# Keeping the scaled norm chunks of the last block's mixer and second FFN norms in PSUM, with deeper run-ahead, early Sqrt table loads and later statistics matmuls

A Trainium2 kernel in raw Bass, reviewed for correctness before it was run.

## The reference

~~~python
import math
import jax, jax.numpy as jnp
from jax import lax
import numpy as np
D_MODEL = 1024
BATCH = 1
SEQ = 256
DEPTH = 2
GRID_W = 64
CTX_LEN = 256
HEAD_DIM = 64
MIX_WIDTH = D_MODEL
FOURIER_GROUPS = 4
FOURIER_WIDTH = MIX_WIDTH // 4
FOURIER_GROUP_DIM = FOURIER_WIDTH // FOURIER_GROUPS
GQA_HEADS = (MIX_WIDTH // 2) // HEAD_DIM
GQA_KV_HEADS = GQA_HEADS // 4
NA_HEADS = (MIX_WIDTH // 4) // HEAD_DIM
NA_WIN_H = 8
NA_WIN_W = 16
Q_BLOCK = 128
ROPE_THETA = 10000.0
ROPE_PAIRS_PER_AXIS = HEAD_DIM // 4
D_FF = 256 * math.ceil(8 * D_MODEL / 3 / 256)
N_BRANCHES = 3
N_MOD = 9
EPS = 1e-6
GQA_Q_WIDTH = GQA_HEADS * HEAD_DIM
GQA_KV_WIDTH = GQA_KV_HEADS * HEAD_DIM
NA_WIDTH = NA_HEADS * HEAD_DIM
PROJ_SPLITS = tuple(int(v) for v in np.cumsum([FOURIER_WIDTH, GQA_Q_WIDTH, GQA_KV_WIDTH, GQA_KV_WIDTH, NA_WIDTH, NA_WIDTH, NA_WIDTH]))
IN_PROJ_WIDTH = PROJ_SPLITS[-1] + N_BRANCHES * D_MODEL
kernel_name = "hybrid_gated_mixer_dit_block"
def rms_norm(x, gain):
    xf = x.astype(jnp.float32)
    y = xf * lax.rsqrt(jnp.mean(xf * xf, axis=-1, keepdims=True) + EPS)
    return (y * gain.astype(jnp.float32)).astype(x.dtype)
def modulate(u, shift, scale):
    return u * (1 + scale) + shift
def swiglu(u, w_in, w_out):
    a, g = jnp.split(u @ w_in, 2, axis=-1)
    return (jax.nn.silu(g) * a) @ w_out
def heads(t, n):
    return t.reshape(t.shape[0], t.shape[1], n, HEAD_DIM)
def axial_rope_tables(seq_len):
    t = jnp.arange(seq_len)
    row = (t // GRID_W).astype(jnp.float32)
    col = (t % GRID_W).astype(jnp.float32)
    freqs = ROPE_THETA ** (-jnp.arange(ROPE_PAIRS_PER_AXIS, dtype=jnp.float32) / ROPE_PAIRS_PER_AXIS)
    ang = jnp.concatenate([row[:, None] * freqs, col[:, None] * freqs], axis=-1)
    return jnp.cos(ang), jnp.sin(ang)
def apply_rope(x, cos, sin):
    xf = x.astype(jnp.float32).reshape(*x.shape[:-1], HEAD_DIM // 2, 2)
    x0, x1 = xf[..., 0], xf[..., 1]
    c, s = cos[None, :, None, :], sin[None, :, None, :]
    out = jnp.stack([x0 * c - x1 * s, x0 * s + x1 * c], axis=-1)
    return out.reshape(x.shape).astype(x.dtype)
def fourier_mix(u):
    b, t, _ = u.shape
    ug = u.astype(jnp.float32).reshape(b, t, FOURIER_GROUPS, FOURIER_GROUP_DIM)
    y = jnp.fft.fft2(ug, axes=(1, 3), norm="ortho").real
    return y.reshape(b, t, FOURIER_WIDTH).astype(u.dtype)
def gqa_attend(q, k, v):
    b, t, h, hd = q.shape
    kvh = k.shape[2]
    qg = q.reshape(b, t, kvh, h // kvh, hd)
    s = jnp.einsum("btkgd,blkd->bkgtl", qg, k).astype(jnp.float32) * (hd ** -0.5)
    p = jax.nn.softmax(s, axis=-1).astype(v.dtype)
    o = jnp.einsum("bkgtl,blkd->btkgd", p, v)
    return o.reshape(b, t, h * hd)
def gqa_latent(q, k_all, v_all):
    b, s, h, hd = q.shape
    qb = jnp.moveaxis(q.reshape(b, s // Q_BLOCK, Q_BLOCK, h, hd), 1, 0)
    out = lax.map(lambda blk: gqa_attend(blk, k_all, v_all), qb)
    return jnp.moveaxis(out, 0, 1).reshape(b, s, h * hd)
def neighbourhood_attention(q, k, v, k_ctx, v_ctx, rpb):
    b, s, nh, hd = q.shape
    rows = s // GRID_W
    kh = min(NA_WIN_H, rows)
    qg = jnp.moveaxis(q.reshape(b, rows, GRID_W, nh, hd), 1, 0)
    kg = k.reshape(b, rows, GRID_W, nh, hd)
    vg = v.reshape(b, rows, GRID_W, nh, hd)
    col = jnp.arange(GRID_W)
    cs = jnp.clip(col - NA_WIN_W // 2, 0, GRID_W - NA_WIN_W)
    band = (col[None, :] >= cs[:, None]) & (col[None, :] < cs[:, None] + NA_WIN_W)
    dc = jnp.clip(col[None, :] - col[:, None], -(NA_WIN_W - 1), NA_WIN_W - 1) + NA_WIN_W - 1
    scale = hd ** -0.5
    def row_block(args):
        q_row, r = args
        rs = jnp.clip(r - kh // 2, 0, rows - kh)
        k_blk = lax.dynamic_slice_in_dim(kg, rs, kh, axis=1)
        v_blk = lax.dynamic_slice_in_dim(vg, rs, kh, axis=1)
        dr = rs + jnp.arange(kh) - r + NA_WIN_H - 1
        bias = rpb[:, dr[:, None, None], dc[None, :, :]]
        bias = jnp.transpose(bias, (0, 2, 1, 3)).astype(jnp.float32)
        s_loc = jnp.einsum("bqhd,bikhd->bhqik", q_row, k_blk).astype(jnp.float32) * scale + bias[None]
        s_loc = jnp.where(band[:, None, :], s_loc, -jnp.inf).reshape(b, nh, GRID_W, kh * GRID_W)
        s_ctx = jnp.einsum("bqhd,bjhd->bhqj", q_row, k_ctx).astype(jnp.float32) * scale
        p = jax.nn.softmax(jnp.concatenate([s_loc, s_ctx], axis=-1), axis=-1).astype(v.dtype)
        p_loc = p[..., : kh * GRID_W].reshape(b, nh, GRID_W, kh, GRID_W)
        p_ctx = p[..., kh * GRID_W:]
        return (jnp.einsum("bhqik,bikhd->bqhd", p_loc, v_blk)
                + jnp.einsum("bhqj,bjhd->bqhd", p_ctx, v_ctx))
    out = lax.map(row_block, (qg, jnp.arange(rows)))
    return jnp.moveaxis(out, 0, 1).reshape(b, s, nh * hd)
def gated_merge(gate_logits, y_f, y_g, y_n):
    g_f, g_g, g_n = jnp.split(jax.nn.sigmoid(gate_logits), N_BRANCHES, axis=-1)
    return g_f * y_f + g_g * y_g + g_n * y_n
def token_mixer(ux, uh, w_in, q_norm, k_norm, na_rpb, w_fourier, w_gqa_out, w_na_out, w_o, cos, sin, ctx_out):
    fx, gqx, gkx, gvx, nqx, nkx, nvx, gatex = jnp.split(ux @ w_in, PROJ_SPLITS, axis=-1)
    fh, gqh, gkh, gvh, nqh, nkh, nvh, gateh = jnp.split(uh @ w_in, PROJ_SPLITS, axis=-1)
    gk_h = rms_norm(heads(gkh, GQA_KV_HEADS), k_norm)
    gv_h = heads(gvh, GQA_KV_HEADS)
    nk_h = heads(nkh, NA_HEADS)
    nv_h = heads(nvh, NA_HEADS)
    y_f = fourier_mix(fx) @ w_fourier
    q = apply_rope(rms_norm(heads(gqx, GQA_HEADS), q_norm), cos, sin)
    k = apply_rope(rms_norm(heads(gkx, GQA_KV_HEADS), k_norm), cos, sin)
    v = heads(gvx, GQA_KV_HEADS)
    y_g = gqa_latent(q, jnp.concatenate([gk_h, k], axis=1), jnp.concatenate([gv_h, v], axis=1)) @ w_gqa_out
    y_n = neighbourhood_attention(heads(nqx, NA_HEADS), heads(nkx, NA_HEADS), heads(nvx, NA_HEADS), nk_h, nv_h, na_rpb) @ w_na_out
    yx = gated_merge(gatex, y_f, y_g, y_n) @ w_o
    if not ctx_out:
        return yx, None
    y_fh = fourier_mix(fh) @ w_fourier
    y_gh = gqa_attend(rms_norm(heads(gqh, GQA_HEADS), q_norm), gk_h, gv_h) @ w_gqa_out
    y_nh = gqa_attend(heads(nqh, NA_HEADS), nk_h, nv_h) @ w_na_out
    yh = gated_merge(gateh, y_fh, y_gh, y_nh) @ w_o
    return yx, yh
def setup_inputs(seed: int = 0) -> dict:
    key = jax.random.key(seed)
    ks = jax.random.split(key, 24)
    f32 = jnp.float32
    L, D = DEPTH, D_MODEL
    def w(k, shape, fan_in, gain=1.0):
        return (gain * fan_in ** -0.5) * jax.random.normal(k, shape, f32)
    def g(k, shape):
        return 1.0 + 0.02 * jax.random.normal(k, shape, f32)
    return {
        "x": jax.random.normal(ks[0], (BATCH, SEQ, D), f32),
        "c": jax.random.normal(ks[1], (BATCH, D), f32),
        "ctx": jax.random.normal(ks[2], (BATCH, CTX_LEN, D), f32),
        "c_ctx": jax.random.normal(ks[3], (D,), f32),
        "mod_w": w(ks[4], (L, D, N_MOD * D), D, 0.5),
        "mod_b": 0.01 * jax.random.normal(ks[5], (L, N_MOD * D), f32),
        "norm_ffn1": g(ks[6], (L, D)),
        "ffn1_w_in": w(ks[7], (L, D, 2 * D_FF), D),
        "ffn1_w_out": w(ks[8], (L, D_FF, D), D_FF),
        "norm_mix": g(ks[9], (L, D)),
        "w_in": w(ks[10], (L, D, IN_PROJ_WIDTH), D),
        "q_norm": g(ks[11], (L, HEAD_DIM)),
        "k_norm": g(ks[12], (L, HEAD_DIM)),
        "na_rpb": 0.1 * jax.random.normal(ks[13], (L, NA_HEADS, 2 * NA_WIN_H - 1, 2 * NA_WIN_W - 1), f32),
        "w_fourier": w(ks[14], (L, FOURIER_WIDTH, D), FOURIER_WIDTH),
        "w_gqa_out": w(ks[15], (L, GQA_Q_WIDTH, D), GQA_Q_WIDTH),
        "w_na_out": w(ks[16], (L, NA_WIDTH, D), NA_WIDTH),
        "w_o": w(ks[17], (L, D, D), D),
        "norm_ffn2": g(ks[18], (L, D)),
        "ffn2_w_in": w(ks[19], (L, D, 2 * D_FF), D),
        "ffn2_w_out": w(ks[20], (L, D_FF, D), D_FF),
        "final_norm": g(ks[21], (D,)),
    }
def reference(x, c, ctx, c_ctx, mod_w, mod_b, norm_ffn1, ffn1_w_in, ffn1_w_out, norm_mix, w_in, q_norm, k_norm, na_rpb, w_fourier, w_gqa_out, w_na_out, w_o, norm_ffn2, ffn2_w_in, ffn2_w_out, final_norm):
    cos, sin = axial_rope_tables(x.shape[1])
    h = ctx
    for l in range(DEPTH):
        last = l == DEPTH - 1
        mx = jnp.split((jax.nn.silu(c) @ mod_w[l] + mod_b[l])[:, None, :], N_MOD, axis=-1)
        mh = jnp.split((jax.nn.silu(c_ctx) @ mod_w[l] + mod_b[l])[None, None, :], N_MOD, axis=-1)
        x = x + 0.5 * mx[2] * swiglu(modulate(rms_norm(x, norm_ffn1[l]), mx[0], mx[1]), ffn1_w_in[l], ffn1_w_out[l])
        h = h + 0.5 * mh[2] * swiglu(modulate(rms_norm(h, norm_ffn1[l]), mh[0], mh[1]), ffn1_w_in[l], ffn1_w_out[l])
        ux = modulate(rms_norm(x, norm_mix[l]), mx[3], mx[4])
        uh = modulate(rms_norm(h, norm_mix[l]), mh[3], mh[4])
        yx, yh = token_mixer(ux, uh, w_in[l], q_norm[l], k_norm[l], na_rpb[l], w_fourier[l], w_gqa_out[l], w_na_out[l], w_o[l], cos, sin, not last)
        x = x + mx[5] * yx
        x = x + 0.5 * mx[8] * swiglu(modulate(rms_norm(x, norm_ffn2[l]), mx[6], mx[7]), ffn2_w_in[l], ffn2_w_out[l])
        if not last:
            h = h + mh[5] * yh
            h = h + 0.5 * mh[8] * swiglu(modulate(rms_norm(h, norm_ffn2[l]), mh[6], mh[7]), ffn2_w_in[l], ffn2_w_out[l])
    return rms_norm(x, final_norm)
_drawn_inputs = setup_inputs
def setup_inputs(seed=0):
    import zlib
    import numpy as np
    out = dict(_drawn_inputs(seed))
    spreads = {}
    factors = {'mod_b': 5.071,
     'norm_ffn1': 8.0,
     'norm_mix': 8.0,
     'q_norm': 8.0,
     'k_norm': 8.0,
     'na_rpb': 8.0,
     'norm_ffn2': 8.0,
     'final_norm': 2.756}
    for name, (base, spread) in spreads.items():
        noise = np.random.default_rng([zlib.crc32(name.encode()), seed]).standard_normal(out[name].shape)
        drawn = base * np.exp(spread * noise) if base else spread * noise
        out[name] = __import__('jax').numpy.asarray(drawn.astype(out[name].dtype))
    for name, factor in factors.items():
        out[name] = (out[name] * factor).astype(out[name].dtype)
    return out
~~~

## The kernel before

This version passed the check below.

Parts that the change does not touch are left out, as marked.

~~~python
from contextlib import ExitStack
import numpy as np
import concourse.bass as bass
from concourse import mybir
F32 = mybir.dt.float32
F32R = mybir.dt.float32r
ALU = mybir.AluOpType
ACT = mybir.ActivationFunctionType
AX_X = mybir.AxisListType.X
P = 128
D = 1024
DC = D // P
SEQ = 256
CTX = 256
TOK = SEQ + CTX
TT = SEQ // P
DEPTH = 2
GRID_W = 64
ROWS = SEQ // GRID_W
HD = 64
KV_HEADS = 2
GQA_CHUNKS = 4
NA_HEADS = 4
WIN_H, WIN_W = 8, 16
D_FF = 2816
FH = D_FF // P // 2
FW = 256
FG = 64
N_MOD = 9
MODC = N_MOD * DC
EPS = 1e-6
COL_F, COL_Q, COL_K, COL_V = 0, 256, 768, 896
COL_NQ, COL_NK, COL_NV, COL_GATE = 1024, 1280, 1536, 1792
MG = 512
MK = 4
MGC = MG // P
N_START = 4
RING = 4
LO_SPLIT = 4
U_GAP = 16
V_MODB, V_N1, V_NM, V_N2, V_FIN, V_C, V_CC, V_QN, V_KN, V_ROWS = 0, 72, 80, 88, 96, 104, 112, 120, 121, 122
class Phase:
    def __init__(self, plan, steps, kd, w=None):
        self.nu, self.steps, self.kd = len(kd), steps, kd
        self.w = w or [1] * len(kd)
        self.g0 = plan["g"]
        self.base = list(plan["loaded"])
# ... lines 48 to 58 left out
def build(nc, t, out):
    ctx = ExitStack()
    sem = {}
    def S(name):
        if name not in sem:
            sem[name] = ctx.enter_context(nc.semaphore(name))
        return sem[name]
    def place(st, name, shape, dt=F32):
        return st.enter_context(nc.sbuf_tensor(name, shape, dt))
    def sb(name, shape, dt=F32):
        return place(ctx, name, shape, dt)
    HEAD = ([("k", COL_K), ("q", 0)] + [("f", COL_F + P * c) for c in range(2)] + [("q", c) for c in range(1, GQA_CHUNKS)]
            + [("v", COL_V)] + [("nk", COL_NK + P * c) for c in range(2)] + [("nq", COL_NQ + P * c) for c in range(2)]
            + [("nv", COL_NV + P * c) for c in range(2)])
    QK = [0, 1, 4, 5, 6]
    ROWS_BANK = [0, 1, 2, 3, 5, 0, 1, 2]
    FILL0 = 8
    plan = {"g": 0, "loaded": [0] * RING}
    FFN_IN, FFN_OUT = [8, 8], [6, 5]
    phases = {}
    for l in range(DEPTH):
        for f in (1, 2):
            if f == 2:
                phases[l, "head"] = Phase(plan, 1, [8] * len(HEAD), [2 if kind == "q" else 1 for kind, _ in HEAD])
                phases[l, "gate"] = Phase(plan, DC, [8, 8, 8, 8], [1, 1, 1, 4])
                phases[l, "wo"] = Phase(plan, DC // 2, [8, 8])
# ... lines 85 to 94 left out
    def late_tokens(l):
        return SEQ if l == DEPTH - 1 else TOK
    def norm_tokens(k):
        return TOK if k < 5 else SEQ
    BG_PARTS = {(0, 1): {("in", 0): 5, ("out", 0): 4, ("in", 1): 5, ("out", 1): 2}, (0, 2): {("in", 0): 4, ("in", 1): 4},
                (1, 1): {("in", 0): 4, ("in", 1): 4}}
    BG_COUNT = {k: sum(v.values()) for k, v in BG_PARTS.items()}
    BG_BASE = {k: N_START + sum(BG_COUNT[o] for o in BG_COUNT if o < k) for k in BG_COUNT}
    START_GROUPS = (2, 0, 3, 1)
    N_COLS = N_MOD * D
    WIDE = 4 * MG
# ... lines 106 to 116 left out
    def wide_loads(G):
        return 16 * sum(len(wide_parts(wide_of(g)[0])) for g in range(N_START, G + 1))
    def wide_done(l, col):
        return N_START + -(-(l * N_COLS + col - N_START * MG) // WIDE)
# ... lines 121 to 134 left out
    for l in range(DEPTH):
        job0.append(job0[-1] + len(jobs(l)))
        z0.append(z0[-1] + (TT if l == DEPTH - 1 else 2 * TT))
    band = sb("band", [P, GRID_W])
# ... lines 139 to 149 left out
    rstd = sb("rstd", [P, TOK])
    tmp = sb("tmp", [P, 4, TOK])
    mod_part = sb("mod_part", [P, MG])
    ident = sb("ident", [P, P])
# ... lines 154 to 162 left out
    colG = sb("colG", [P, 6, 2, DC])
    eps_col = sb("eps_col", [P, 1])
    shift_sum = sb("shift_sum", [P, 2, 2])
    gq = sb("gq", [P, DEPTH])
    smax = sb("smax", [P, 2, 2])
    rsum = sb("rsum", [P, 2, 2])
    rstd_col = sb("rstd_col", [P, 2 * TOK // P])
    row_sq = sb("row_sq", [P, 2 * TT])
# ... lines 171 to 193 left out
    with ExitStack() as st:
# ... lines 195 to 199 left out
            Vn = place(st2, "Vn", [P, 4, 3 * P])
            bias = place(st2, "bias", [P, TT, NA_HEADS, SEQ])
            with ExitStack() as st3:
                probs = place(st3, "probs", [P, 2, 2, TOK])
                pT = place(st3, "pT", [P, 2, 4, SEQ])
            with ExitStack() as st3:
                dft_tok = place(st3, "dft_tok", [P, 2, TT, SEQ])
                dft_chan = place(st3, "dft_chan", [P, 2 * P])
                fT = place(st3, "fT", [P, 2, TOK])
                Zs = place(st3, "Zs", [P, 2, 4, 2 * P])
        with ExitStack() as st2:
            mg_hi = place(st2, "mg_hi", [P, DC, TOK], F32R)
            mg_lo = place(st2, "mg_lo", [P, DC, TOK], F32R)
            sig = place(st2, "sig", [P, 3, TOK])
    rope_cs = tmp[:, 3, :].rearrange("p (a t) -> p a t", a=2)
    vT = tmp[:, 0:3, :]
    def wo_bank(m):
        return 6 if m == 1 else 2 + m % 2
    def first_sig(j, n):
        return (sq[:, 0, 0:n], sq[:, 1, 0:n], root[:, 0:n])[j]
    def y_cols(d):
        return tmp[:].rearrange("p a (b n) -> p (a b) n", n=SEQ)[:, d, :].rearrange("p a n -> p (a n)")
    def head_sq(c, n):
        return (sq[:, 0, 0:n], sq[:, 1, 0:n], tmp[:, 2, 0:n])[c % 3]
    bank = ctx.enter_context(nc.psum_tensor("bank", [P, 8, 512], F32))
    vec_bank = bank[:, 4, 0:DEPTH * V_ROWS].rearrange("p (l r) -> p l r", l=DEPTH)
    START_BANKS = ((2, 0), (3, 3), (7, 7))
    def scaled_chunk(k, d, v):
        cols = slice(SEQ * v, SEQ * v + SEQ)
        return bank[:, START_BANKS[d][v], cols] if k == 0 and d < len(START_BANKS) else tmp[:, d % 3, cols]
    w_loaded = [S(f"w_loaded{i}") for i in range(RING)]
    mod_loaded = [S(f"mod_loaded{i}") for i in range(2)]
    first_loaded = [S(f"first_loaded{i}") for i in range(2 * N_START)]
    early_loaded = [S(f"early_loaded{i}") for i in range(RING)]
    rows_loaded = [S(f"rows_loaded{i}") for i in range(2)]
    vec_loaded = S("vec_loaded")
    ident_loaded = S("ident_loaded")
    const_loaded = S("const_loaded")
    def wait(eng, s, value):
        if not (isinstance(value, int) and value <= 0):
            eng.wait_ge(s, value)
    def turns(eng, n, body, peel=False):
        lo = int(peel)
        for q in range(lo):
            body(q)
        if n - lo > 1:
            with eng.Fori(lo, n) as i:
                body(i)
        elif n - lo == 1:
            body(lo)
    def bodies(eng, n, body, mods, peel=False):
        if mods:
            for i in range(n):
                body(i)
        else:
            turns(eng, n, body, peel)
    def finished(ph, j, c, i=0, per=0):
        return ph.at(j, c, i, per)[1] + 1
    def ffn_step(l, f, half):
        return ((2 * l + f - 1) * 2 + half) * FH
    def out_step(l, f, half=0):
        return DC + l * 5 * DC + {1: half * DC, 0: 2 * DC, 2: (3 + half) * DC}[f]
    def x_count(k):
        l, w = divmod(k - 1, 3)
        return out_step(l, (1, 0, 2)[w], 0 if w == 1 else 1)
    def norm_of(l, f):
        return 3 * l + {1: 0, 0: 1, 2: 2}[f]
    def phase_of(k):
        l, w = divmod(k, 3)
        return phases[((l, 1, "in", 0), (l, "head"), (l, 2, "in", 0))[w]]
    def bodies_of_mods(l, f, part, half):
        parts = BG_PARTS.get((l, f), {})
        if (part, half) not in parts:
            return None
        names = list(parts)
        first = BG_BASE[l, f] + sum(parts[o] for o in names[:names.index((part, half))])
        lead = 1 if part == "in" and half == 0 and norm_of(l, f) else 0
        return {lead + q: first + q for q in range(parts[part, half])}
    def mods_done(l, f):
        return N_START + sum(BG_COUNT[k] for k in BG_COUNT if k <= (l, f)) // (DC // 2)
    def sums_before(k):
        return DC * (k - 1) - max(k - 5, 0)
    def last_direct(k, m):
        return norm_tokens(k) == SEQ and isinstance(m, int) and m == DC - 1
    MEAN_AT = {2 * TOK: 1, TOK + SEQ: 2, 2 * SEQ: 1}
    SPREAD_AT = {2 * TOK: 3, TOK + SEQ: 4, 2 * SEQ: 4}
    def first_bank(k):
        l, w = divmod(k, 3)
        return 0 if w == 1 else 2 * (ffn_step(l, (1, 0, 2)[w], 0) % 2)
    def first_x(k):
        if norm_tokens(k) == SEQ:
            return u_hi, u_lo
        return (first_hi_m, first_lo_m) if k % 3 == 2 else (first_hi_f, first_lo_f)
    def first_operand(k, v, cols=slice(0, SEQ)):
        if v:
            return u_hi[:, :, SEQ:TOK], u_lo[:, :, SEQ:TOK]
        return tuple(a[:, :, cols] for a in first_x(k))
    def folded_step(l, f, s):
        return norm_tokens(norm_of(l, f)) == SEQ and not (isinstance(s, int) and s == FH - 1)
    def folded_unit(l, f, half, i, c):
        return norm_tokens(norm_of(l, f)) == SEQ and not (half == 1 and isinstance(i, int) and i == DC // 2 - 1 and c == 1)
    def lo_half(n, hi_, lo_):
        return hi_[:, :, SEQ:TOK] if n == SEQ else lo_[:, :, 0:n]
    def u_lo_of(k):
        return lo_half(norm_tokens(k), u_hi, u_lo)
    def sums_of(at, b):
        return bank[:, at, SEQ * b:SEQ * b + SEQ]
    def first_half(k, u, v):
        return bank[:, first_bank(k) + u, 0:SEQ] if v == 0 else bank[:, 6 + u, 0:SEQ]
    block = ctx.enter_context(nc.Block())
    @block.sync
    def _(sp):
        sp.dma_start(ident[:], t["c_ident"]).then_inc(ident_loaded, 16)
        sp.dma_start(vec_rows[:], t["vec_rows"]).then_inc(vec_loaded, 16)
        for s in range(2):
# ... lines 315 to 342 left out
        for key in order:
            ph = phases[key]
            l = key[0]
            if len(key) == 4:
                _, f, part, half = key
                w = t[f"ffn{f}_w_in"][l] if part == "in" else t[f"ffn{f}_w_out"][l]
# ... lines 349 to 402 left out
    def _(pool):
# ... lines 404 to 406 left out
        pool.memset(ones_f[:], 1.0).then_inc(S("ones_set"), 1)
        pool.memset(eps_col[:], EPS).then_inc(S("ones_set"), 1)
        pool.memset(sil[:], 0.0).then_inc(S("sil_cleared"), 1)
        def lo_early(part):
# ... lines 411 to 422 left out
        for key in order:
            ph = phases[key]
            l = key[0]
            if len(key) == 4:
                def body(i, steps=2):
                    if ph.g0 == 0 and isinstance(i, int) and i == 0:
# ... lines 429 to 439 left out
            elif key[1] == "head":
                for idx in range(len(HEAD)):
                    lo(ph, idx, 0)
            elif key[1] == "gate":
# ... lines 444 to 447 left out
    def _(act):
        def hi(ph, j, c, i=0, per=0):
            slot, g, loaded = ph.at(j, c, i, per)
            n = ph.kd[j]
            act.wait_ge(w_loaded[slot], loaded)
            wait(act, S("w_used"), g - RING + 1)
            act.activation(w_hi[:, slot, 0:n, :], w_raw[:, slot, 0:n, :], ACT.Copy).then_inc(S("w_hi_ready"), 1)
        def hi_early(q, part):
            ks = slice(LO_SPLIT * part, LO_SPLIT * part + LO_SPLIT)
            act.wait_ge(w_loaded[q] if part else early_loaded[q], 16)
            act.activation(w_hi[:, q, ks, :], w_raw[:, q, ks, :], ACT.Copy)\
               .then_inc(S("w_hi_ready") if part else S("early_hi_ready"), 1)
        def first_hi(key):
            ph = phases[key]
            for q in range(2):
                hi(ph, q % ph.nu, q // ph.nu)
        def following(key):
            at = order.index(key) + 1
            return order[at] if at < len(order) else None
        def square_at(M, k, par, m, n):
            act.wait_ge(S("x_done"), M + 1)
            wait(act, S("ssq_added"), sums_before(k) + m - 1)
            act.activation(sq[:, par, 0:n], x[:, bass.ds(m, 1), 0:n].rearrange("p a n -> p (a n)"), ACT.Square).then_inc(S("sq_ready"), 1)
        def first_scaled(k, m, i=0):
            act.wait_ge(S("x_done"), x_count(k) + m + 1 + i * 2)
            for v in range(norm_tokens(k) // SEQ):
                cols = slice(SEQ * v, SEQ * v + SEQ)
                last = act.activation(first_operand(k, v)[0][:, bass.ds(m + i * 2, 1)].rearrange("p a n -> p (a n)"),
                                      x[:, bass.ds(m + i * 2, 1), cols].rearrange("p a n -> p (a n)"),
                                      ACT.Copy, scale=colA[:, k, v, bass.ds(m + i * 2, 1)])
            last.then_inc(S("first_hi_done"), 1)
        def root_of(k):
            n = norm_tokens(k) // P
            act.wait_ge(S("ms_ready"), k)
            act.activation(root[:, 0:n], bank[:, 4, 0:n], ACT.Sqrt, bias=eps_col[:, 0:1]).then_inc(S("root_ready"), 1)
        def norm(k, key=None):
            n = norm_tokens(k)
            if k:
                ph = phases[key]
                root_of(k)
                for q in (3,) if k % 3 == 2 else (2, 3):
                    hi(ph, q % ph.nu, q // ph.nu)
            for d in range(DC):
                if k == 0 and d == DC // 2:
                    copy_mod(2)
                    hi_early(0, 1)
                    hi_early(1, 1)
                    copy_mod(3)
                    load_mod(BG_BASE[0, 1])
                q = DC * k + d
                if k == 0 and d % (DC // 2) == 0:
                    act.wait_ge(S("start_shift"), 2 * d // DC + 1)
                act.wait_ge(S("t_ready"), q + 1)
                for v in range(n // SEQ):
                    if k and SEQ * v + SEQ == n:
                        if d < DC - 1:
                            act.wait_ge(S("first_used"), (DC - 1) * (k - 1) + d + 1)
                        else:
                            act.wait_ge(S("w_used"), finished(ph, 1 % ph.nu, 1 // ph.nu))
                    cols = slice(SEQ * v, SEQ * v + SEQ)
                    last = act.activation(u_hi[:, d, cols], scaled_chunk(k, d, v), ACT.Identity, bias=colB[:, k, v, d:d + 1])
# ... lines 509 to 534 left out
        def ffn(l, f):
            k = norm_of(l, f)
            n = norm_tokens(k)
            nxt = norm_of(l, f) + 1
            if (l, f) in BG_BASE and k:
                act.wait_ge(S("u_ready"), DC * k + 1)
# ... lines 541 to 544 left out
            for half in (0, 1):
# ... lines 546 to 558 left out
                def first_silu():
                    act.wait_ge(S("gate_scaled"), 2 * l + f - 1)
                    for v in range(n // SEQ):
                        cols = slice(SEQ * v, SEQ * v + SEQ)
                        last = act.activation(sg[:, s0 % 2, cols], sg[:, s0 % 2, cols], ACT.Silu, bias=shift_sum[:, 1, v:v + 1])
                    last.then_inc(S("silu_ready"), 1)
                def body(i):
                    start = half == 0 and isinstance(i, int) and i == 0
                    for c in range(2):
                        if start and c == 0:
                            if not k:
                                for j in range(2):
                                    hi(ph, j, 2)
                        elif not start:
                            for j in range(2):
                                hi(ph, j, c + 1, i, 2)
                        if c == 1:
                            next_mod(mods, i)
                        if start and c == 0 and k:
                            first_silu()
                        else:
                            silu(c + i * 2, c, i)
                bodies(act, FH // 2, body, mods, peel=half == 0)
                first_hi(following(key))
                silu(FH - 1, FH - 1)
                key = (l, f, "out", half)
                ph = phases[key]
                mods = bodies_of_mods(l, f, "out", half)
                m0 = out_step(l, f, half)
                ahead = 2 if half == 1 and n == SEQ else 1
                for c in range(1, ahead):
                    for j in range(2):
                        hi(ph, j, c)
                def body(i, tail=False):
                    for c in range(2):
                        if not (tail and c + ahead > 1):
                            for j in range(2):
                                hi(ph, j, c + ahead, i, 2)
                        if tail and c == 0 and following(key):
                            first_hi(following(key))
                        if c == 1:
                            next_mod(mods, i)
                        if half == 1:
                            square_at(m0 + c + i * 2, nxt, c, c + i * 2, norm_tokens(nxt))
                            if nxt < 6:
                                first_scaled(nxt, c, i)
                bodies(act, DC // 2 - 1, body, mods, peel=half == 1 and nxt == 1)
                body(DC // 2 - 1, tail=True)
        act.wait_ge(S("vec_ready"), 1)
        act.wait_ge(S("sil_cleared"), 1)
        act.activation(sil[:, :, 0:2].rearrange("p k v -> p v k"), vec[:, 0, V_C:V_C + 2 * DC].rearrange("p (v k) -> p v k", v=2),
                       ACT.Silu).then_inc(S("sil_ready"), 1)
        for a in range(2 * TT):
            act.wait_ge(rows_loaded[a // TT], 16)
            act.activation(u_lo[:, 2 * a:2 * a + 2, :].rearrange("p a n -> p (a n)"), tok_rows[:, a, :], ACT.Square,
                           accum_out=row_sq[:, a:a + 1]).then_inc(S("row_sq_done"), 1)
        act.wait_ge(S("ones_set"), 3)
        act.wait_ge(S("row_sq_done"), 2 * TT)
        act.activation(root[:, 0:2 * TT], row_sq[:], ACT.Sqrt, bias=eps_col[:, 0:1], scale=1.0 / D).then_inc(S("root_ready"), 1)
        for G in range(2):
            copy_mod(G)
        hi_early(0, 0)
        norm(0)
        for l in range(DEPTH):
# ... lines 623 to 636 left out
            def root_head(c):
# ... lines 638 to 640 left out
                n = 2 * n // P if by_token(l) else n
                act.activation(root[:, 0:n], bank[:, 4, 0:n], ACT.Sqrt, bias=eps_col[:, 0:1]).then_inc(S("qk_root"), 1)
            def copy_head(idx, dst, at):
                n = head_tokens(l, HEAD[idx][0])
                act.wait_ge(S("w_used"), finished(ph, idx, 0))
                return act.activation(dst[:, 0:n], bank[:, at, 0:n], ACT.Copy, scale=HD ** -0.5 if HEAD[idx][0] == "nq" else 1.0)
            def hi_ahead(idx):
                if idx < len(HEAD):
                    hi(ph, idx, 0)
                else:
                    hi(phases[l, "gate"], (idx - len(HEAD)) % 4, (idx - len(HEAD)) // 4)
            square_head(0)
            square_head(1)
# ... lines 654 to 676 left out
            NP = len(js) // 2
            def exps(q):
                kind, c, up, s = js[q]
                J = job0[l] + q
# ... lines 681 to 683 left out
                for b in range(TT):
                    last = act.activation(probs[:, J % 2, b, 0:keys], bank[:, 2 * (J % 2) + b, 0:keys], ACT.Exp,
                                          bias=smax[:, J % 2, b:b + 1], accum_out=rsum[:, J % 2, b:b + 1])
                last.then_inc(S("exp_done"), 1)
            def copy_pt(q):
                J = job0[l] + q
# ... lines 690 to 695 left out
            def evict(u):
# ... lines 697 to 701 left out
                elif kind == "gate":
# ... lines 703 to 706 left out
                    if at < 2:
                        hi_ahead(len(HEAD) + at + RING)
                elif kind == "vt":
                    copy_vn(at)
# ... lines 711 to 721 left out
            n = late_tokens(l)
            def gate(i, j):
                act.wait_ge(S("w_used"), finished(ph, j, 0, i, 1))
                wait(act, S("prod_done"), DC * l + i)
                act.activation(sig[:, j, 0:n], bank[:, j, 0:n], ACT.Sigmoid).then_inc(S("sig_ready"), 1)
            act.wait_ge(S("fill_copied"), 9 * (l + 1))
            for j in range(3):
                act.activation(first_sig(j, n), first_sig(j, n), ACT.Sigmoid).then_inc(S("sig_ready"), 1)
            def body(i, last=False):
                hi(ph, 2, 0, i, 1)
                gate(i, 0)
                hi(ph, 3, 0, i, 1)
                gate(i, 1)
                if not last:
                    hi(ph, 0, 1, i, 1)
                    gate(i, 2)
                    hi(ph, 1, 1, i, 1)
                else:
                    first_hi((l, "wo"))
                    gate(i, 2)
            with act.Fori(1, DC - 1) as i:
                body(i)
            body(DC - 1, last=True)
            key = (l, "wo")
            ph = phases[key]
            k = norm_of(l, 2)
            nph = phases[following(key)]
            ahead = [(ph, q) for q in range(2, DC)] + [(nph, q) for q in range(3)]
            hi(ph, 0, 1)
            for m in range(DC):
                p_, q = ahead[m + 1]
                hi(p_, q % 2, q // 2)
                square_at(out_step(l, 0) + m, k, m % 2, m, norm_tokens(k))
                first_scaled(k, m)
            norm(k, following(key))
            ffn(l, 2)
            if l + 1 < DEPTH:
                norm(k + 1, (l + 1, 1, "in", 0))
        act.wait_ge(S("row_ms"), 1)
        act.activation(root[:, 0:TT], bank[:, 4, 0:TT], ACT.Sqrt, bias=eps_col[:, 0:1]).then_inc(S("root_ready"), 1)
        act.wait_ge(S("row_rstd"), 1)
        for a in range(TT):
            act.wait_ge(S("yt_first"), a + 1)
            act.activation(y_rows[:, a, 0:512], bank[:, 2 * a, :], ACT.Copy, scale=rstd[:, a:a + 1]).then_inc(S("y_rows_act"), 1)
    @block.vector
    def _(dve):
        chain = [0]
        def link(ins):
            chain[0] += 1
            ins.then_inc(S("dve_chain"), 1)
            dve.wait_ge(S("dve_chain"), chain[0])
        def columns_scale(k, d0=0, d1=DC):
            l, w = k // 3, k % 3
            a0, a1 = 3 * DC * w + DC + d0, 3 * DC * w + DC + d1
            both = lambda cols: cols.unsqueeze(1).to_broadcast([P, 2, d1 - d0])
            rows = vec if k else vec_bank
            gain = rows[:, l, V_N1 + DC * w + d0:V_N1 + DC * w + d1]
            link(dve.tensor_tensor(colA[:, k, :, d0:d1], modcol[:, l, :, a0:a1], both(rows[:, l, a0:a1]), ALU.add))
            link(dve.scalar_tensor_tensor(out=colA[:, k, :, d0:d1], in0=colA[:, k, :, d0:d1], scalar=1.0, in1=both(gain),
                                          op0=ALU.add, op1=ALU.mult))
        def columns_shift(k, d0=0, d1=DC):
            l, w = k // 3, k % 3
            b0, b1 = 3 * DC * w + d0, 3 * DC * w + d1
# ... lines 785 to 802 left out
        def add_squares(k, m, par, n):
            if last_direct(k, m):
                return
            dve.wait_ge(S("sq_ready"), DC * (k - 1) + m + 1)
            wait(dve, S("ssq_added"), sums_before(k) + m)
            dve.tensor_tensor(ssq[:, 0:n], ssq[:, 0:n], sq[:, par, 0:n], ALU.add).then_inc(S("ssq_added"), 1)
        def first_split(k, m, i=0):
            dve.wait_ge(S("first_hi_done"), DC * (k - 1) + m + 1 + i * 2)
            for v in range(norm_tokens(k) // SEQ):
                xs = x[:, bass.ds(m + i * 2, 1), SEQ * v:SEQ * v + SEQ].rearrange("p a n -> p (a n)")
                hs, ls = (a[:, bass.ds(m + i * 2, 1)].rearrange("p a n -> p (a n)") for a in first_operand(k, v))
# ... lines 814 to 816 left out
        def rstd_of(k):
            n = norm_tokens(k)
            tiles = n // P
            dve.wait_ge(S("root_ready"), k + 1)
# ... lines 821 to 831 left out
        def start_norm():
            def scaled(d, vs=(0, 1)):
                if d >= DC // 2 + 1:
                    dve.wait_ge(S("u_ready"), d - 2)
# ... lines 836 to 849 left out
            start_scale(0)
            scaled(0)
            scaled(1)
            start_shift(0)
            scaled(2, (0,))
            left(0)
            scaled(2, (1,))
            scaled(3, (0,))
            left(1)
            scaled(3, (1,))
            left(2)
            left(3)
            start_scale(1)
            scaled(half)
            scaled(half + 1)
            start_shift(1)
            scaled(half + 2)
            for d in range(half, DC):
                left(d)
                if d == half:
                    scaled(DC - 1)
        def norm(k):
            n = norm_tokens(k)
            rstd_of(k)
            dve.wait_ge(S("rstd_spread"), k + 1)
            def scaled(d):
                if d >= 3:
                    dve.wait_ge(S("u_ready"), DC * k + d - 2)
                for v in range(n // SEQ):
                    last = scale(k, d, v)
                last.then_inc(S("t_ready"), 1)
            scaled(0)
            for d in range(DC):
                q = DC * k + d
                if d + 1 < DC:
                    scaled(d + 1)
                dve.wait_ge(S("u_hi_done"), q + 1)
                for v in range(n // SEQ):
                    last = remainder(k, d, v)
                last.then_inc(S("u_ready"), 1)
            dve.wait_ge(S("rstd_copied"), k)
            ph = phase_of(k)
            dve.wait_ge(S("w_used"), finished(ph, 1 % ph.nu, 1 // ph.nu))
            b = first_bank(k)
            link(dve.tensor_copy(shift_sum[:], bank[:, b:b + 2, SEQ:SEQ + 2]))
        def mod_extract(G, layer, group):
            dve.wait_ge(S("mod_turned"), G + 1)
            parts = bank[:, 7, :].rearrange("p (a j r) -> p r a j", a=MGC, j=4)[:, 0:2]
            dve.tensor_reduce(modcol[:, layer, :, bass.ds(group * MGC, MGC)], parts, AX_X, ALU.add).then_inc(S("mod_kept"), 1)
        def wide_extract(mods, i):
            if not (mods and i in mods and wide_of(mods[i])[1] == DC // 2 - 1):
                return
            G = mods[i]
            dve.wait_ge(S("mod_mm"), 2 * G + 2)
            link(dve.transpose(mod_part[:], bank[:, 6, :]))
            rows = mod_part[:].rearrange("p (a r) -> p r a", r=32)[:, 0:2]
            parts = wide_parts(wide_of(G)[0])
            for at, l, col, n in parts:
                last = dve.tensor_copy(modcol[:, l, :, col // P:(col + n) // P], rows[:, :, at // P:(at + n) // P])
                if at + n < WIDE:
                    link(last)
            last.then_inc(S("mod_kept"), 1)
        def add_halves(at, sums):
            return dve.tensor_reduce(sums, bank[:, at, :].rearrange("p (h n) -> p n h", h=2), AX_X, ALU.add)
        def update_halves(done, b, m, k, count):
            dve.wait_ge(S("w_used"), done)
            xs = x[:, bass.ds(m, 1), 0:SEQ].rearrange("p a n -> p (a n)")
            for h, added in ((0, "x_half_done"), (1, "x_done")):
                if h:
                    dve.wait_ge(S("x_half_done"), count)
                dve.scalar_tensor_tensor(out=xs, in0=bank[:, b, SEQ * h:SEQ * h + SEQ], scalar=colG[:, k, 0, bass.ds(m, 1)],
                                         in1=xs, op0=ALU.mult, op1=ALU.add).then_inc(S(added), 1)
        def update(done, b, m, k, n):
            dve.wait_ge(S("w_used"), done)
            for v in range(n // SEQ):
                cols = slice(SEQ * v, SEQ * v + SEQ)
# ... lines 926 to 929 left out
        def ffn(l, f):
            k = norm_of(l, f)
            n = norm_tokens(k)
            nxt = k + 1
            for half in (0, 1):
                s0 = ffn_step(l, f, half)
# ... lines 936 to 954 left out
                def first_hidden():
                    b = s0 % 2
                    dve.wait_ge(S("w_used"), finished(phases[l, f, "in", 0], 1, 0))
                    for u, (dst, done) in ((1, (sg, "gate_scaled")), (0, (hf, "up_scaled"))):
                        for v in range(n // SEQ):
                            cols = slice(SEQ * v, SEQ * v + SEQ)
                            last = dve.tensor_tensor(dst[:, b, cols], first_half(k, u, v), rstd[:, cols], ALU.mult)
                        last.then_inc(S(done), 1)
                    dve.wait_ge(S("up_scaled"), 2 * l + f - 1)
                    dve.wait_ge(S("silu_ready"), s0 + 1)
# ... lines 965 to 983 left out
                else:
                    if k < 5:
                        dve.wait_ge(S("mod_kept"), wide_done(nxt // 3, (nxt % 3 * 3 + 2) * D))
                        columns_norm(nxt)
                    link(dve.memset(ssq[:], 0.0))
                m0 = out_step(l, f, half)
                mods = bodies_of_mods(l, f, "out", half)
                def body(i):
                    for c in range(2):
                        done = finished(phases[l, f, "out", half], 1, c, i, 2)
                        if folded_unit(l, f, half, i, c):
                            update_halves(done, 4 + c, c + i * 2, k, half * DC + c + 1 + i * 2)
                        else:
                            update(done, 4 + c, c + i * 2, k, n)
                        if half == 1:
                            add_squares(nxt, c + i * 2, c, norm_tokens(nxt))
                            if nxt < 6:
                                first_split(nxt, c, i)
                            else:
                                m = c + i * 2
# ... lines 1004 to 1006 left out
                    wide_extract(mods, i)
                bodies(dve, DC // 2 - 1, body, mods, peel=half == 1 and nxt == 1)
                body(DC // 2 - 1)
        dve.wait_ge(S("ones_set"), 3)
# ... lines 1011 to 1030 left out
        for l in range(DEPTH):
# ... lines 1032 to 1091 left out
            def maximum(q):
                kind, c, up, s = js[q]
                J = job0[l] + q
# ... lines 1095 to 1144 left out
            def normalise(q):
                kind, c, up, s = js[q]
                J = job0[l] + q
                keys = TOK if s == 0 else CTX
                dve.wait_ge(S("exp_done"), J + 1)
                link(dve.reciprocal(rrec[:, J % 2, :], rsum[:, J % 2, :]))
                for b in range(TT):
                    last = dve.tensor_scalar(probs[:, J % 2, b, 0:keys], probs[:, J % 2, b, 0:keys], rrec[:, J % 2, b:b + 1],
                                             None, ALU.mult)
                last.then_inc(S("p_ready"), 1)
            def copy_pt(q):
                kind, c, up, s = js[q]
                J = job0[l] + q
# ... lines 1158 to 1166 left out
            NP = len(js) // 2
# ... lines 1168 to 1186 left out
            def body(i):
                dve.wait_ge(S("sig_ready"), 3 * MG0 + 3 + i * 3)
                dve.wait_ge(S("w_used"), finished(phases[key], 3, 0, i, 1))
                for j in range(3):
                    gates = first_sig(j, n) if isinstance(i, int) and i == 0 else sig[:, j, 0:n]
                    last = dve.tensor_tensor(tmp[:, j, 0:n], bank[:, 3 + j, 0:n], gates, ALU.mult)
                last.then_inc(S("prod_done"), 1)
                dve.wait_ge(S("prod_done"), MG0 + 1 + i)
                dve.tensor_tensor(tmp[:, 3, 0:n], tmp[:, 0, 0:n], tmp[:, 1, 0:n], ALU.add).then_inc(S("sum_step"), 1)
                dve.wait_ge(S("sum_step"), 2 * MG0 + 1 + i * 2)
                dve.tensor_tensor(tmp[:, 3, 0:n], tmp[:, 3, 0:n], tmp[:, 2, 0:n], ALU.add).then_inc(S("sum_step"), 1)
                dve.wait_ge(S("sum_step"), 2 * MG0 + 2 + i * 2)
                ms = mg_hi[:, bass.ds(i, 1), 0:n].rearrange("p a n -> p (a n)")
                dve.tensor_copy(ms, tmp[:, 3, 0:n]).then_inc(S("mg_hi_done"), 1)
                dve.wait_ge(S("mg_hi_done"), MG0 + 1 + i)
                dve.tensor_tensor(mg_lo[:, bass.ds(i, 1), 0:n].rearrange("p a n -> p (a n)"), tmp[:, 3, 0:n],
                                  ms.bitcast(F32), ALU.subtract).then_inc(S("mg_ready"), 1)
            turns(dve, DC, body, peel=True)
# ... lines 1205 to 1208 left out
            for m in range(DC):
                update(finished(phases[l, "wo"], m % 2, m // 2), wo_bank(m), m, k, late_tokens(l))
                add_squares(k + 1, m, m % 2, norm_tokens(k + 1))
                first_split(k + 1, m)
            norm(k + 1)
# ... lines 1214 to 1223 left out
    def _(pe):
# ... lines 1225 to 1249 left out
        def pair(ph, units, dsts, n, k, first=True):
# ... lines 1251 to 1258 left out
            for kk in range(DC):
# ... lines 1260 to 1265 left out
                for u, (s, d, nn) in enumerate(zip(slots, dsts, n)):
                    ends = kk == 0, kk == DC - 1
                    if not early and norm_tokens(k) == SEQ:
                        last = folded(d, s, kk, u_hi[:, kk], *ends)
                    elif not early:
# ... lines 1271 to 1279 left out
                if early:
                    if kk < DC - 1:
                        last.then_inc(S("first_used"), 1)
                    if kk == MEAN_AT[sum(n)]:
                        mean_square(k)
                    if kk == SPREAD_AT[sum(n)]:
                        spread(k)
        def start_pairs(n):
# ... lines 1288 to 1317 left out
        def token_sums(k):
            direct = last_direct(k, DC - 1)
            pe.wait_ge(S("ssq_added"), sums_before(k + 1))
            for a in range(norm_tokens(k) // P):
                last = pe.matmul(bank[:, 4, a:a + 1], ssq[:, P * a:P * a + P], ones_mean[:, 0:1], start=True, stop=not direct)
                if direct:
# ... lines 1324 to 1329 left out
        def spread(k):
            n = norm_tokens(k)
            pe.wait_ge(S("rstd_diag"), k + 1)
            pe.matmul(bank[:, 5, 0:n], ones_f[:], rstd[:, 0:n], start=True, stop=True).then_inc(S("rstd_spread"), 1)
# ... lines 1334 to 1359 left out
        def ffn(l, f):
            k = norm_of(l, f)
            n = norm_tokens(k)
            for half in (0, 1):
                ph = phases[l, f, "in", half]
# ... lines 1365 to 1389 left out
                ph = phases[l, f, "out", half]
                m0 = out_step(l, f, half)
                mods = bodies_of_mods(l, f, "out", half)
                def body(i):
# ... lines 1394 to 1439 left out
        for l in range(DEPTH):
# ... lines 1441 to 1443 left out
            ph = phases[l, "head"]
            nh = len(HEAD)
            pe.wait_ge(const_loaded, 16 * 3)
            def statistics(c):
# ... lines 1448 to 1557 left out
            NP = len(js) // 2
# ... lines 1559 to 1605 left out
            def transposes(q):
                kind, c, up, s = js[q]
                J = job0[l] + q
# ... lines 1609 to 1657 left out
            N = len(js)
# ... lines 1659 to 1680 left out
            ph = phases[l, "wo"]
            m0 = out_step(l, 0)
            pe.wait_ge(S("sig_ready"), 3 * (MG0 + DC))
            slots, goals = zip(*(ph.at(j, 0)[:2] for j in range(2)))
# ... lines 1685 to 1710 left out
IN_NAMES = ["x", "c", "ctx", "c_ctx", "mod_w", "mod_b", "norm_ffn1", "ffn1_w_in", "ffn1_w_out", "norm_mix", "w_in", "q_norm",
            "k_norm", "na_rpb", "w_fourier", "w_gqa_out", "w_na_out", "w_o", "norm_ffn2", "ffn2_w_in", "ffn2_w_out", "final_norm"]
def constants():
# ... lines 1714 to 1736 left out
    c["c_band"] = np.where(np.tile(inside, (2, 1)), 0.0, -1e30).astype(f32)
# ... lines 1738 to 1745 left out
def kernel(**inputs):
# ... lines 1747 to 1762 left out
    for name, v in feed.items():
        arrays[f"in_{name}"] = v
        t[name] = nc.dram_tensor(f"in_{name}", v.shape, mybir.dt.from_np(v.dtype), kind="ExternalInput").ap()
    out = nc.dram_tensor("out_y", (SEQ, D), F32, kind="ExternalOutput").ap()
# ... lines 1767 to 1770 left out
~~~

## The change

For norms 4 and 5 the scaled chunks between VectorE and ScalarE move from `tmp` to PSUM space that those norms leave free. The bias step then reads from the memory nearer to ScalarE. VectorE may run two chunks ahead over the three rotating buffers. A dummy Sqrt loads the activation table before the root is needed, and the mean and spread matmuls of the 256-token norm move later in the early pair so that TensorE stalls less.

~~~diff
--- before.py
+++ after.py
@@ -225,9 +225,15 @@
     vec_bank = bank[:, 4, 0:DEPTH * V_ROWS].rearrange("p (l r) -> p l r", l=DEPTH)
     START_BANKS = ((2, 0), (3, 3), (7, 7))
     def scaled_chunk(k, d, v):
         cols = slice(SEQ * v, SEQ * v + SEQ)
-        return bank[:, START_BANKS[d][v], cols] if k == 0 and d < len(START_BANKS) else tmp[:, d % 3, cols]
+        if k == 0 and d < len(START_BANKS):
+            return bank[:, START_BANKS[d][v], cols]
+        if k == 4:
+            return bank[:, 2 + v, SEQ:TOK] if d % 3 == 2 else bank[:, (4, 7)[d % 3], cols]
+        if k == 5:
+            return bank[:, (4, 6, 7)[d % 3], cols]
+        return tmp[:, d % 3, cols]
     w_loaded = [S(f"w_loaded{i}") for i in range(RING)]
     mod_loaded = [S(f"mod_loaded{i}") for i in range(2)]
     first_loaded = [S(f"first_loaded{i}") for i in range(2 * N_START)]
     early_loaded = [S(f"early_loaded{i}") for i in range(RING)]
@@ -280,10 +286,10 @@
     def sums_before(k):
         return DC * (k - 1) - max(k - 5, 0)
     def last_direct(k, m):
         return norm_tokens(k) == SEQ and isinstance(m, int) and m == DC - 1
-    MEAN_AT = {2 * TOK: 1, TOK + SEQ: 2, 2 * SEQ: 1}
-    SPREAD_AT = {2 * TOK: 3, TOK + SEQ: 4, 2 * SEQ: 4}
+    MEAN_AT = {2 * TOK: 1, TOK + SEQ: 2, 2 * SEQ: 3}
+    SPREAD_AT = {2 * TOK: 3, TOK + SEQ: 4, 2 * SEQ: 5}
     def first_bank(k):
         l, w = divmod(k, 3)
         return 0 if w == 1 else 2 * (ffn_step(l, (1, 0, 2)[w], 0) % 2)
     def first_x(k):
@@ -475,8 +481,10 @@
                 last = act.activation(first_operand(k, v)[0][:, bass.ds(m + i * 2, 1)].rearrange("p a n -> p (a n)"),
                                       x[:, bass.ds(m + i * 2, 1), cols].rearrange("p a n -> p (a n)"),
                                       ACT.Copy, scale=colA[:, k, v, bass.ds(m + i * 2, 1)])
             last.then_inc(S("first_hi_done"), 1)
+        def load_root():
+            act.activation(rsum[:, 0, 0:1], eps_col[:, 0:1], ACT.Sqrt)
         def root_of(k):
             n = norm_tokens(k) // P
             act.wait_ge(S("ms_ready"), k)
             act.activation(root[:, 0:n], bank[:, 4, 0:n], ACT.Sqrt, bias=eps_col[:, 0:1]).then_inc(S("root_ready"), 1)
@@ -584,8 +592,10 @@
                 key = (l, f, "out", half)
                 ph = phases[key]
                 mods = bodies_of_mods(l, f, "out", half)
                 m0 = out_step(l, f, half)
+                if half == 1 and nxt == 6:
+                    load_root()
                 ahead = 2 if half == 1 and n == SEQ else 1
                 for c in range(1, ahead):
                     for j in range(2):
                         hi(ph, j, c)
@@ -747,13 +757,19 @@
             k = norm_of(l, 2)
             nph = phases[following(key)]
             ahead = [(ph, q) for q in range(2, DC)] + [(nph, q) for q in range(3)]
             hi(ph, 0, 1)
+            if norm_tokens(k) == SEQ:
+                load_root()
             for m in range(DC):
                 p_, q = ahead[m + 1]
                 hi(p_, q % 2, q // 2)
-                square_at(out_step(l, 0) + m, k, m % 2, m, norm_tokens(k))
-                first_scaled(k, m)
+                if last_direct(k, m):
+                    first_scaled(k, m)
+                    square_at(out_step(l, 0) + m, k, m % 2, m, norm_tokens(k))
+                else:
+                    square_at(out_step(l, 0) + m, k, m % 2, m, norm_tokens(k))
+                    first_scaled(k, m)
             norm(k, following(key))
             ffn(l, 2)
             if l + 1 < DEPTH:
                 norm(k + 1, (l + 1, 1, "in", 0))
@@ -878,12 +894,15 @@
                 for v in range(n // SEQ):
                     last = scale(k, d, v)
                 last.then_inc(S("t_ready"), 1)
             scaled(0)
+            done = 1
             for d in range(DC):
                 q = DC * k + d
-                if d + 1 < DC:
-                    scaled(d + 1)
+                ahead = 2 if k >= 4 and d else 1
+                while done < min(DC, d + ahead + 1):
+                    scaled(done)
+                    done += 1
                 dve.wait_ge(S("u_hi_done"), q + 1)
                 for v in range(n // SEQ):
                     last = remainder(k, d, v)
                 last.then_inc(S("u_ready"), 1)
~~~

## The check

The check is the build for the chip, then a run in the instruction-level simulator with its race detector on. The run must end, and the outputs must be finite and agree with the reference within bounds. The ways it can end:

A. it passes
B. a data race: two accesses to the same memory (SBUF, PSUM or DRAM) that nothing orders, a PSUM bank conflict among them
C. a semaphore race: a wait that different increments can meet, or an increment or clear that is not ordered with a wait and can change what the wait sees
D. deadlock or hang: instructions wait on each other for ever, whether the build finds the cycle, the simulator stops, or the run times out
E. NaN or inf turns up in an output or on the way
F. wrong values: finite, but they differ from the reference by more than the check allows
G. a read of memory that was never written or still holds another tile's data, or an access out of bounds
H. the build refuses the kernel: no space, an operand or instruction that the hardware rules do not allow, or a check of the builder such as low-precision accumulation
I. the chip stops the program with an error

## The review, before the run

**Rotation and run-ahead.** `scaled(d)` waits for `u_ready >= DC*k + d - 2`, so the remainder of chunk d-3 has finished. That remainder waited for `u_hi_done`, so ScalarE has also left the slot. With `ahead = 2`, trip d issues `scaled(d+2)`, which needs `u_ready` of DC*k + d. The remainders of chunks 0 to d-1 are already issued, so there is no cycle. At d=0 only chunk 1 is issued; at d=1, chunks 2 and 3. Every chunk is scaled once, so the `t_ready` count is unchanged.

**Operands.** Chunks are fp32. Norm 0 already writes chunks to PSUM and reads them back through the same helpers, so the operand forms are proven.

**Bank 4.** The order is token sums, `ms_ready`, ScalarE root, `root_ready`, VectorE, then the spread, then `scaled(0)`. All earlier users are ordered. Head statistics return to bank 4 only after squares that appear to depend on VectorE work following the norm.

**Norm 5, banks 4, 6, 7.** One 256-token half only. The first pair sits in banks `first_bank(5)` = 0 and 1, because `ffn_step(1,2,0)` = 66 is even. The next step uses 2 and 3, and the spread uses 5. `wo_bank(1)` = 6 is consumed by VectorE long before. No background mod work runs in (1,2). This looks safe.

**Norm 4, bank 7.** The first pair has TOK + SEQ columns: banks 0 and 1 for v=0, bank 6 for v=1 of the k unit. Bank 7 is not written by that pair.

**Norm 4, banks 2 and 3: least trusted.** Chunks 2 and 5 go to `bank[:, 2 + v, SEQ:TOK]`. Banks 4 and 7 hold both halves in one bank, but here each half takes the upper 256 columns of a different bank. That layout makes sense only if columns 0:SEQ of both banks are in use.

The likely user is the second head pair, the two "f" units at HEAD indices 2 and 3. In the last layer these should produce only 256 columns each. The PE lines that place them are not shown. Banks 0, 1, 4, 5, 6 and 7 are otherwise taken during this norm.

That pair consumes `u_hi`/`u_lo` chunk by chunk. TensorE may therefore accumulate f for chunk 0 into banks 2 and 3 once the first `u_ready` of this norm arrives. Meanwhile VectorE writes chunk 5 there (`scaled(5)` needs only `u_ready` 35), ScalarE reads it for `u_hi`, and VectorE reads it again for the remainder.

`u_ready`, `t_ready` and `u_hi_done` order the chunk bytes. None of them keeps TensorE out of the bank. Disjoint columns do not help: the Trainium skill's PSUM page states that two engines in one bank and quadrant collide whatever columns they touch. All 128 partitions are used, so quadrants do not separate them either. The old `tmp` slots had no such exposure.

**Semaphores and deadlock.** Moving `MEAN_AT` to 3 and `SPREAD_AT` to 5 affects only the 2*SEQ pair, which is norm 5. The sums wait for squares and splits that do not wait on that early pair. Swapping `first_scaled` and `square_at` at m=7 keeps both counts. `add_squares` skips that m, so VectorE does not wait on it.

**`load_root`.** It writes `rsum[:, 0, 0:1]`. The last `normalise` reads precede `prod_done`, which ScalarE waited for in the gates. The second call comes after many ordered ScalarE instructions. `eps_col` is set under `ones_set`.

**Numerics.** The arithmetic is unchanged; fp32 in PSUM equals fp32 in SBUF.

The remaining doubt is whether the hidden f pair really runs in banks 2 and 3, and whether the detector works at bank granularity.

Chances: A 0.33, B 0.55, C 0.02, D 0.03, E 0.01, F 0.02, G 0.02, H 0.01, I 0.01.
Forecast: B

## The result

The version failed with a data race.

~~~text
PsumBankConflict: PSUM bank conflict (core 0): PE WRITE(bank) and the earlier DVE WRITE(bank) both use PSUM bank 2, partitions 0-31, and nothing orders them: the earlier instruction is DVE instruction #905 and engine PE is only synchronized with DVE instructions through #904. Two engines may not access one 2048-byte PSUM bank within the same 32-partition quadrant at the same time, reads included and whether or not their bytes overlap (here partitions 0-127 on DVE and 0-127 on PE): the bank is one single-ported RAM per partition and the hardware does not arbitrate. On trn2 the NEFF runs to completion and NRT reports TRAINIUM_NC_ERROR_TYPE_PSUM_COLLISION (NRT_EXEC_COMPLETED_WITH_ERR, code 1004), a colliding read can return corrupted data and a colliding Activation or DVE write is mostly dropped; measured for every pairing of a PE write, an Activation read or write and a DVE read or write in one block, clean across quadrants and across banks. Order the two with a semaphore wait, or put them on different banks. (neuron-cc's scheduler fences such pairs, in a pass concourse does not run; Tile serializes the accesses to each PSUM bank.)
Prior Instruction I-6440 : DVE TensorScalarPtr out=[dt.float32@bank_set+1280:[[4096, 128], [1, 256]]] in=[dt.float32@x_set+1024:[[4096, 128], [1, 256]], dt.float32@colA_set+66:[[96, 128], [1, 1]], dt.float32@bank_set+2560:[[4096, 128], [1, 256]]] op0=AluOpType.mult reverse0=False op1=AluOpType.mult reverse1=False apply_transpose=False is_tensor_scalar_addr=False is_scalar_tensor_tensor=True is_tensor_tensor_scan=False negate_second_output=False 
Current Instruction I-14382 :  PE Matmult wait:S[u_ready]>=33 out=[dt.float32@bank_set+1024:[[4096, 128], [1, 256]]] in=[dt.float32r@u_hi_set:[[4096, 128], [1, 256]], dt.float32r@w_hi_set:[[4096, 128], [1, 128]]] start_tensor_calc=True stop_tensor_calc=False tile_size=(128, 128) tile_position=(0, 0) 
~~~

## The repair

A later version passed the same check. Against the failing version:

~~~diff
--- before.py
+++ after.py
@@ -222,20 +222,20 @@
     def head_sq(c, n):
         return (sq[:, 0, 0:n], sq[:, 1, 0:n], tmp[:, 2, 0:n])[c % 3]
     bank = ctx.enter_context(nc.psum_tensor("bank", [P, 8, 512], F32))
     vec_bank = bank[:, 4, 0:DEPTH * V_ROWS].rearrange("p (l r) -> p l r", l=DEPTH)
     START_BANKS = ((2, 0), (3, 3), (7, 7))
     def scaled_chunk(k, d, v):
         cols = slice(SEQ * v, SEQ * v + SEQ)
         if k == 0 and d < len(START_BANKS):
             return bank[:, START_BANKS[d][v], cols]
-        if k == 4:
-            return bank[:, 2 + v, SEQ:TOK] if d % 3 == 2 else bank[:, (4, 7)[d % 3], cols]
+        if k == 4 and d % 3 < 2:
+            return bank[:, (4, 7)[d % 3], cols]
         if k == 5:
             return bank[:, (4, 6, 7)[d % 3], cols]
         return tmp[:, d % 3, cols]
     w_loaded = [S(f"w_loaded{i}") for i in range(RING)]
     mod_loaded = [S(f"mod_loaded{i}") for i in range(2)]
     first_loaded = [S(f"first_loaded{i}") for i in range(2 * N_START)]
     early_loaded = [S(f"early_loaded{i}") for i in range(RING)]
     rows_loaded = [S(f"rows_loaded{i}") for i in range(2)]
     vec_loaded = S("vec_loaded")
~~~

## Why

**The fault.** It is in the new line of `scaled_chunk`: `return bank[:, 2 + v, SEQ:TOK] if d % 3 == 2 else bank[:, (4, 7)[d % 3], cols]`. For `k == 4` this puts chunks 2 and 5 into columns 256:512 of banks 2 and 3. TensorE uses columns 0:256 of bank 2 in the same period, and nothing orders the two.

**The VectorE side.** The offsets in the message identify the write.
- `bank_set+1280` is 2·512 + 256, so bank 2, column 256, which is `bank[:, 2 + v, SEQ:TOK]` with v=0.
- `x_set+1024` is 2·512, so chunk d=2, columns 0:256.
- `colA_set+66` is 4·16 + 0·8 + 2, so k=4, v=0, d=2.
- `bank_set+2560` is bank 5, which holds the spread rstd.

The instruction is therefore the v=0 half of `scaled(2)` in norm 4.

**The TensorE side.** The matmul writes `bank_set+1024`, which is bank 2, columns 0:256. It reads the start of `u_hi`, so chunk 0, tokens 0:256. Its wait is `S[u_ready]>=33`, and 33 = 8·4 + 1, so it waits for chunk 0 of norm 4 and nothing later.

**The order of events.** VectorE issues `scaled(0)`, `scaled(1)` (trip d=0 has `ahead` 1), then the remainder of chunk 0, whose last half raises `u_ready` to 33. In trip d=1 the next VectorE instruction is the v=0 half of `scaled(2)`. That `scaled` has no wait of its own, because it waits only for `d >= 3`.

This agrees with "the earlier instruction is DVE instruction #905 and engine PE is only synchronized with DVE instructions through #904". The increment that releases TensorE comes just before the VectorE write to the bank TensorE is about to open. The columns differ, but the rule covers the bank within a quadrant, and both sides use partitions 0-127.

**Not the cause.** The deeper run-ahead is not needed. With the old `if d + 1 < DC: scaled(d + 1)`, `scaled(2)` also came directly after the remainder of chunk 0.

**The repair.** `if k == 4 and d % 3 < 2:` keeps chunks 0, 1, 3, 4, 6 and 7 in banks 4 and 7. Chunks 2 and 5 fall through to `tmp[:, d % 3, cols]`, as before the change. No scaled chunk of norm 4 then touches banks 2 or 3. This cures the conflict by removing the shared bank; it does not hide it.

The repair changes nothing else. `load_root`, `MEAN_AT`, `SPREAD_AT`, the swapped order at the last chunk, the `ahead` loop and the norm 5 banks all stay, and that version passes.

**Not settled.** The message does not name the head unit that the matmul serves. The "f" pair fits the width, the bank and the reading of `u_hi`, but the lines that choose its destination are left out. Bank 3, chunk 5, and the ScalarE and VectorE reads of these slots look exposed in the same way, but the printed message reports one conflict and none of these.

## On a chip

Yes, it can do harm: the Trainium skill's page "PSUM — Partial Sum Buffer" says that a TensorE write and a VectorE access overlapping in one bank and quadrant raise `PSUM_COLLISION` even on disjoint columns. The run then completes with status 1004 and the VectorE write is mostly dropped, which here would spoil chunk 2 of norm 4. Whether the two overlap in time on a chip was not run, but the code lets both start just after the same increment.

## The review in hindsight

The forecast was right and it named the banks. The deciding step was to ask why this slot was split over two banks: "That layout makes sense only if columns 0:SEQ of both banks are in use." From there it found that `u_ready` orders the bytes of the chunk and not the bank, and that disjoint columns do not help.

The example could have been an earlier one. The review worked out chunk 5, "`scaled(5)` needs only `u_ready` 35", which is a sound case, but the exposure begins with chunk 2. `scaled(2)` has no wait and sits directly after the increment to 33 that releases the matmul in the message. Listing the VectorE instructions of trips d=0 and d=1 in order would have given that pair.

The review named two remaining doubts behind the 0.33 left on A: the destination of the second pair, which stands in lines left out above, and whether the detector works at bank granularity. The message has since shown a TensorE write to bank 2, columns 0:256, and a check that applies "whether or not their bytes overlap".

## What to carry to other kernels

When scratch data moves from SBUF to a spare part of PSUM, list every engine that touches each chosen bank during the data's whole life, not only the columns that are free. A semaphore that says an operand is ready orders only what came before its increment. If the producer's next instruction writes the bank the consumer is about to open, that semaphore does not order the two. Check that a wait orders each pair of accesses to the bank by different engines, whichever comes first, and otherwise add the wait or choose another bank.
